# A change to a kernel

A Trainium2 kernel in Tile. Each change is traced through the code before it is run; then its result is given, and at the end why.

## The inputs

From the reference program:

~~~python
D_MODEL = 1024
BATCH = 1
SEQ = 512
DEPTH = 2
DEC_BATCH = 8
DEC_SEQ = 1
PAST_LEN = 1024
PAGE_SIZE = 128
RET_HEADS = 4
RET_DK = 64
RET_DV = 128
RET_CHUNK = 128
ATT_HEADS = 4
KV_HEADS = 2
HEAD_DIM = 64
WINDOW = 128
ATT_BLOCK = 128
CONV_CH = 256
CONV_K = 31
FFN_DIM = 2816
EPS = 1e-6
NEG_INF = -1e30
SPLITS = (RET_HEADS * RET_DK, RET_HEADS * RET_DK, RET_HEADS * RET_DV, RET_HEADS * RET_DV,
          ATT_HEADS * HEAD_DIM, KV_HEADS * HEAD_DIM, KV_HEADS * HEAD_DIM, 2 * CONV_CH)
IN_DIM = sum(SPLITS)
MIX_DIM = RET_HEADS * RET_DV + ATT_HEADS * HEAD_DIM + CONV_CH
kernel_name = 'hymba_style_retention_swa_conformer_step'
_drawn_inputs = setup_inputs
def setup_inputs(seed: int = 0) -> dict:
    key = jax.random.key(seed)
    ks = iter(jax.random.split(key, 32))
    f32 = jnp.float32
    def nrm(shape, scale):
        return jax.random.normal(next(ks), shape, f32) * scale
    def gain(shape):
        return 1.0 + nrm(shape, 0.1)
    swa_buf = min(WINDOW, PAST_LEN)
    return {
        'x_prompt': nrm((BATCH, SEQ, D_MODEL), 1.0),
        'x_sample': nrm((DEC_BATCH, DEC_SEQ, D_MODEL), 1.0),
        'state_ret': nrm((DEPTH, DEC_BATCH, RET_HEADS, RET_DK, RET_DV), 0.5),
        'cache_k_win': nrm((DEPTH, DEC_BATCH, swa_buf, KV_HEADS, HEAD_DIM), 1.0),
        'cache_v_win': nrm((DEPTH, DEC_BATCH, swa_buf, KV_HEADS, HEAD_DIM), 1.0),
        'state_conv': nrm((DEPTH, DEC_BATCH, CONV_K - 1, CONV_CH), 0.5),
        'ffn1_norm': gain((DEPTH, D_MODEL)),
        'ffn1_wg': nrm((DEPTH, D_MODEL, FFN_DIM), D_MODEL ** -0.5),
        'ffn1_wu': nrm((DEPTH, D_MODEL, FFN_DIM), D_MODEL ** -0.5),
        'ffn1_wd': nrm((DEPTH, FFN_DIM, D_MODEL), FFN_DIM ** -0.5),
        'mix_norm': gain((DEPTH, D_MODEL)),
        'w_in': nrm((DEPTH, D_MODEL, IN_DIM), D_MODEL ** -0.5),
        'ret_norm_g': gain((DEPTH, RET_HEADS, RET_DV)),
        'q_norm_g': gain((DEPTH, HEAD_DIM)),
        'k_norm_g': gain((DEPTH, HEAD_DIM)),
        'sinks': nrm((DEPTH, ATT_HEADS), 0.5),
        'conv_w': nrm((DEPTH, CONV_K, CONV_CH), CONV_K ** -0.5),
        'conv_b': nrm((DEPTH, CONV_CH), 0.02),
        'conv_ln_g': gain((DEPTH, CONV_CH)),
        'conv_ln_b': nrm((DEPTH, CONV_CH), 0.02),
        'conv_pw': nrm((DEPTH, CONV_CH, CONV_CH), CONV_CH ** -0.5),
        'w_out': nrm((DEPTH, MIX_DIM, D_MODEL), MIX_DIM ** -0.5),
        'ffn2_norm': gain((DEPTH, D_MODEL)),
        'ffn2_wg': nrm((DEPTH, D_MODEL, FFN_DIM), D_MODEL ** -0.5),
        'ffn2_wu': nrm((DEPTH, D_MODEL, FFN_DIM), D_MODEL ** -0.5),
        'ffn2_wd': nrm((DEPTH, FFN_DIM, D_MODEL), FFN_DIM ** -0.5),
    }
def setup_inputs(seed=0):
    import zlib
    import numpy as np
    out = dict(_drawn_inputs(seed))
    spreads = {}
    factors = {'q_norm_g': 3.873, 'sinks': 8.0, 'conv_b': 3.648, 'conv_ln_b': 7.222}
    for name, (base, spread) in spreads.items():
        noise = np.random.default_rng([zlib.crc32(name.encode()), seed]).standard_normal(out[name].shape)
        drawn = base * np.exp(spread * noise) if base else spread * noise
        out[name] = __import__('jax').numpy.asarray(drawn.astype(out[name].dtype))
    for name, factor in factors.items():
        out[name] = (out[name] * factor).astype(out[name].dtype)
    return out
~~~

## The kernel

This version passes the check below. Parts that the changes do not touch are left out, as marked.

~~~python
import math
from contextlib import ExitStack
import numpy as np
import concourse.bass as bass
import concourse.tile as tile
from concourse import mybir
from concourse._compat import with_exitstack
F32 = mybir.dt.float32
F32R = mybir.dt.float32r
AF = mybir.ActivationFunctionType
ALU = mybir.AluOpType
AX = mybir.AxisListType
DEPTH, D, SEQ, NB = 2, 1024, 512, 8
KD = D // 128
NT = SEQ + NB
HN = NT // 2
FFN = 2816
NF = FFN // 128
NG = 2
GF = NF // NG
CK = 31
EPS = 1e-6
UNIT = 2 * NT
CT = 8
LNEXP, SILU = "natural_log_exp_and_others", "silu_and_others"
P_OFF, P_COLS = {}, 0
# ... lines 27 to 32 left out
C_OFF, C_COLS = {}, 0
# ... lines 34 to 39 left out
def shape_constants():
    c = np.zeros((128, C_COLS), np.float64)
    def put(name, a):
        a = np.asarray(a, np.float64)
        a = a.reshape(a.shape[0], -1)
        c[: a.shape[0], C_OFF[name] : C_OFF[name] + a.shape[1]] = a
# ... lines 46 to 48 left out
    p = np.arange(128)
    put("ident", np.eye(128))
    j, i = p[:, None, None], p[None, None, :]
    put("decT", np.where(i >= j, 0.125 * np.exp(-lg[None, :, None] * (j + 1)), 0.0))
    head = 2 * np.arange(2)[None, :] + (p // 64)[:, None]
    put("qdec", np.exp(lg[head][:, :, None] * (i + 1)))
    put("kdec", 0.125 * np.exp(lg[None, :] * (127 - p[:, None])))
    put("cd", np.exp(lg[head] * 128))
    put("gs", np.exp(lg[head]))
    dist = p[:, None, None] + 128 - np.arange(256)[None, None, :]
    put("bias", np.where((dist >= 0) & (dist < 128), -slope[None, :, None] * dist, -1e30))
    r = np.arange(32)
    put("bias32", -slope[r // 8][:, None] * (127 - p[None, :]))
    put("diag32", (r % 8)[:, None] == np.arange(8)[None, :])
    put("pmask", np.broadcast_to(np.arange(8)[None, :, None] == (r % 8)[None, None, :], (128, 8, 32)))
    put("blk64", ((p // 64)[:, None] == (p // 64)[None, :]) / 64.0)
    return c.astype(np.float32)
INPROJ = (
    "CA0", "CG0", "CA1", "CG1", "AQ0", "AQ1", "AK0", "AV0", "RV0", "RV1", "RV2", "RV3",
    "RK0", "RK1", "RQ0", "RQ1", "RG0", "RG1", "RG2", "RG3",
)
OUT_A, OUT_B = ("A0", "A1"), ("R0", "R1", "R2", "R3", "C0", "C1")
@with_exitstack
def step_kernel(ctx: ExitStack, tc: tile.TileContext, io: dict):
    nc = tc.nc
    def pool(name, bufs, **kw):
        return ctx.enter_context(tc.tile_pool(name=name, bufs=bufs, **kw))
    const = pool("const", 1)
    wraw = pool("wraw", 3)
    wspl = pool("wspl", 3)
    units = pool("units", 20)
    work = pool("work", 6)
    small = pool("small", 1)
    psum = pool("psum", 4, space=bass.MemoryType.PSUM)
    dram = pool("dram", 2, space=bass.MemoryType.DRAM)
    x = const.tile([128, KD, NT], F32, name="x")
    xh = const.tile([128, KD, NT], F32R, name="xh")
    xl = const.tile([128, KD, NT], F32R, name="xl")
    acc = const.tile([128, NT], F32, name="acc")
    R = const.tile([128, NT], F32, name="R")
    Rd = const.tile([128, 2, NT], F32, name="Rd")
    par = const.tile([128, DEPTH, P_COLS], F32, name="par")
    cc = const.tile([128, C_COLS], F32, name="cc")
    epst = const.tile([128, 1], F32, name="epst")
    ones = {}
    def cst(name, *shape):
        n = int(np.prod(shape))
        a = cc[:, C_OFF[name] : C_OFF[name] + n]
        if len(shape) == 2:
            a = a.rearrange("p (a b) -> p a b", a=shape[0])
        return a
    def prm(l, name, i=0, n=1):
        o = P_OFF[name] + i
        return par[:, l, o : o + n]
    ident = cst("ident", 128)
    def v2(t):
        return t.rearrange("p (a b) -> p a b", a=2)
    def unit(dt=F32):
        return units.tile([128, UNIT], dt, tag="m", name="m")
    def wt(name, n=NT, dt=F32, bufs=None):
        return work.tile([128, n], dt, tag="t", name=name)
    def ptile():
        return psum.tile([128, 2, 512], F32, tag="o", name="o")
    NCH = io["w"].shape[0]
    raw, spl, at, pending = {}, {}, [0], []
    def ensure_load(i):
        if i < NCH and i not in raw:
            t = wraw.tile([128, CT * 128], F32, tag="w", name="w")
            nc.sync.dma_start(t, io["w"][i])
            raw[i] = t
    def split_hi(i):
        if i < NCH and i not in spl:
            ensure_load(i)
            t, raw[i] = raw[i], None
            h = wspl.tile([128, CT * 128], F32R, tag="wh", name="wh")
            lo = wspl.tile([128, CT * 128], F32R, tag="wl", name="wl")
            nc.scalar.copy(h, t)
            spl[i] = (h, lo)
            pending.append((h, lo, t))
    def split_lo():
        while pending:
            h, lo, t = pending.pop(0)
            nc.vector.tensor_sub(lo, t, h.bitcast(F32))
    def next_tile(ahead=True):
        i, c = divmod(at[0], CT)
        if c == 0 and ahead:
            for j in (i, i + 1, i + 2):
                split_hi(j)
            split_lo()
            ensure_load(i + 3)
            ensure_load(i + 4)
        at[0] += 1
        s = slice(c * 128, (c + 1) * 128)
        return spl[i][0][:, s], spl[i][1][:, s]
    def mm3(o, w, vh, vl, first, last):
        for i, (a, b) in enumerate(((w[0], vl), (w[0], vh), (w[1], vh))):
            for s in range(2):
                nc.tensor.matmul(
                    o[:, s, :HN], lhsT=a, rhs=b[:, s * HN : (s + 1) * HN],
                    start=first and i == 0, stop=last and i == 2,
                )
    act = [None]
    def table(name):
        if act[0] != name:
            nc.scalar.preload_act_table_set(name)
            act[0] = name
    def split(h, lo, src):
        nc.scalar.copy(h, src)
        nc.vector.tensor_sub(lo, src, h.bitcast(F32))
    def colsum(o, w, parts):
        for i, v in enumerate(parts):
            for s in range(2):
                nc.tensor.matmul(
                    o[:, s, :HN], lhsT=w, rhs=v[:, s * HN : (s + 1) * HN],
                    start=i == 0, stop=i == len(parts) - 1,
                )
    def rsqrt(out, o, fill=None, n=0):
        m = o[:, :, :HN]
        y0, t = wt("y0"), wt("nt")
        table(LNEXP)
        nc.scalar.activation(v2(y0), m, AF.Ln, bias=epst)
        nc.scalar.activation(y0, y0, AF.Exp, scale=-0.5)
        nc.scalar.activation(t, y0, AF.Square, scale=math.sqrt(0.5))
        if fill:
            fill(n)
        nc.vector.scalar_tensor_tensor(v2(t), m, epst[:, :1], v2(t), op0=ALU.add, op1=ALU.mult)
        nc.vector.scalar_tensor_tensor(out, t, 1.5, y0, op0=ALU.subtract, op1=ALU.mult, reverse0=True)
    def prep(l, gain, k):
        g = prm(l, gain, k)
        nc.scalar.activation(xh[:, k], x[:, k], AF.Copy, scale=g)
        nc.vector.scalar_tensor_tensor(
            xl[:, k], x[:, k], g, xh[:, k].bitcast(F32), op0=ALU.mult, op1=ALU.subtract
        )
        if k == 0:
            nc.scalar.activation(acc, x[:, k], AF.Square)
        else:
            s = wt("sq")
            nc.scalar.activation(s, x[:, k], AF.Square)
            nc.vector.tensor_add(acc, acc, s)
    def norm():
        ah, al = wt("ah", dt=F32R), wt("al", dt=F32R)
        split(ah, al, acc)
        o = ptile()
        colsum(o, ones[1024], (ah, al))
        rsqrt(R, o)
# ... lines 194 to 222 left out
    def mix(l, after):
        cq = []
        def fill(n):
            split_lo()
            for _ in range(min(n, len(cq))):
                cq.pop(0)()
        def two(t):
            return t[:, :UNIT].rearrange("p (c t) -> p c t", c=2)
        conv = {}
        def conv_setup(c):
            u = unit()
            ub = u[:, : 30 + SEQ]
            us = u[:, 30 + SEQ : 30 + SEQ + NB * CK].rearrange("p (b t) -> p b t", b=NB)
            nc.gpsimd.memset(ub[:, :30], 0.0)
            nc.gpsimd.dma_start(us[:, :, :30], io["s_conv"][l, c])
            conv["u", c] = ub, us
        def conv_a(c, o):
            if c == 0:
                conv["y"] = two(unit())
            conv_setup(c)
            a = wt("ca")
            nc.vector.scalar_tensor_tensor(v2(a), o[:, :, :HN], 0.5, v2(R), op0=ALU.mult, op1=ALU.mult)
            conv["a", c] = a
        def conv_g(c, o):
            g = wt("cg")
            ub, us = conv["u", c]
            a = conv.pop(("a", c))
            nc.vector.tensor_mul(v2(g), o[:, :, :HN], v2(R))
            table(SILU)
            nc.scalar.activation(g, g, AF.Tanh, scale=0.5)
            nc.vector.scalar_tensor_tensor(ub[:, 30:], g[:, :SEQ], 1.0, a[:, :SEQ], op0=ALU.add, op1=ALU.mult)
            nc.vector.scalar_tensor_tensor(us[:, :, 30], g[:, SEQ:], 1.0, a[:, SEQ:], op0=ALU.add, op1=ALU.mult)
            nc.gpsimd.dma_start(io["o_convp"][l, c], ub[:, SEQ:])
            nc.gpsimd.dma_start(io["o_convs"][l, c], us[:, :, 1:])
        def conv_tap(c, j):
            w = prm(l, "conv_w", c * CK + j)
            ub, y = conv["u", c][0], conv["y"][:, c, :SEQ]
            if j == 0:
                nc.vector.tensor_scalar(y, ub[:, :SEQ], w, prm(l, "conv_b", c), op0=ALU.mult, op1=ALU.add)
            else:
                nc.vector.scalar_tensor_tensor(y, ub[:, j : j + SEQ], w, y, op0=ALU.mult, op1=ALU.add)
        def conv_sample(c):
            t = wt("cs")[:, : NB * CK].rearrange("p (b t) -> p b t", b=NB)
            w = prm(l, "conv_w", c * CK, CK).unsqueeze(1).to_broadcast([128, NB, CK])
            y = conv["y"][:, c, SEQ:]
            nc.vector.tensor_mul(t, conv["u", c][1], w)
            nc.vector.reduce_sum(y, t, axis=AX.X)
            nc.vector.tensor_scalar(y, y, prm(l, "conv_b", c), None, op0=ALU.add)
        def conv_mean():
            y = conv["y"]
            conv["hl"] = hi, lo = two(unit(F32R)), two(unit(F32R))
            split(hi, lo, y)
            o = ptile()
            colsum(o, ones[256], [hi[:, 0], hi[:, 1], lo[:, 0], lo[:, 1]])
            yc = conv["yc"] = two(unit())
            for c in range(2):
                nc.vector.tensor_sub(v2(yc[:, c]), v2(y[:, c]), o[:, :, :HN])
            nc.scalar.activation(y, yc, AF.Square)
            split(hi, lo, y)
        def conv_norm():
            y, yc = conv["y"], conv["yc"]
            hi, lo = conv["hl"]
# ... lines 285 to 288 left out
            for c in range(2):
                nc.vector.tensor_mul(y[:, c], yc[:, c], r)
                table(SILU)
                nc.scalar.activation(
                    y[:, c], y[:, c], AF.Silu, scale=prm(l, "ln_g", c), bias=prm(l, "ln_b", c)
                )
                split(hi[:, c], lo[:, c], y[:, c])
        def conv_out():
            hi, lo = conv["hl"]
            conv["o"] = two(unit(F32R)), two(unit(F32R))
            for m in range(2):
                o = ptile()
                for k in range(2):
                    s = slice(k * 256 + m * 128, k * 256 + m * 128 + 128)
                    mm3(o, (pw[0][:, s], pw[1][:, s]), hi[:, k], lo[:, k], k == 0, k == 1)
                h_, l_ = (t[:, m] for t in conv["o"])
                nc.scalar.copy(v2(h_), o[:, :, :HN])
                nc.vector.tensor_sub(v2(l_), o[:, :, :HN], v2(h_).bitcast(F32))
        att = {}
        def att_setup():
            att["q"] = two(unit())
            kz = att["k"] = two(unit())
            for v in range(2):
                nc.gpsimd.memset(kz[64 * (1 - v) : 64 * (2 - v), v], 0.0)
            knew = att["knew"] = unit()[:, :1024].rearrange("p (b j) -> p b j", b=NB)
            vnew = att["vnew"] = unit()[:, :1024].rearrange("p (b j) -> p b j", b=NB)
            nc.gpsimd.dma_start(knew[:, :, :127], io["c_k"][l][:, :, 1:])
            nc.gpsimd.dma_start(vnew[:127], io["c_v"][l][:, 1:].rearrange("b j c -> j b c"))
            att["v"] = unit()[:, :NT]
            m = att["m"] = unit()
            att["vtk"] = m[:, :512].rearrange("p (c d) -> p c d", c=4)
            nc.gpsimd.memset(m[:, 512:768], 0.0)
            att["o"] = two(unit(F32R)), two(unit(F32R))
        def att_norm(name, o):
            a = wt("az")
            nc.vector.tensor_mul(v2(a), o[:, :, :HN], v2(R))
            s, h_, l_ = wt("asq"), wt("ah", dt=F32R), wt("al", dt=F32R)
            nc.scalar.activation(s, a, AF.Square)
            split(h_, l_, s)
            def rest():
                o = ptile()
                colsum(o, ones[64], (h_, l_))
                r = wt("ar")
                rsqrt(r, o, fill)
                if name == "AK0":
                    for v in range(2):
                        s = slice(64 * v, 64 * v + 64)
                        kz = att["k"][s, v]
                        nc.vector.scalar_tensor_tensor(
                            kz, a[s], prm(l, "k_g")[s], r[s], op0=ALU.mult, op1=ALU.mult
                        )
                        nc.scalar.copy(att["knew"][s, :, 127], kz[:, SEQ:])
                        nc.gpsimd.dma_start(io["o_kp"][l, s], kz[:, SEQ - 128 : SEQ])
                    nc.gpsimd.dma_start(io["o_ks"][l], att["knew"])
                else:
                    q = att["q"][:, int(name[2])]
                    nc.vector.scalar_tensor_tensor(q, a, qg8[:, l : l + 1], r, op0=ALU.mult, op1=ALU.mult)
            att[name] = rest
        def att_v(o):
            av = att["v"]
            nc.vector.tensor_mul(v2(av), o[:, :, :HN], v2(R))
            nc.gpsimd.dma_start(io["o_vp"][l], av[:, SEQ - 128 : SEQ])
            def rest():
                o = ptile()
                for c in range(4):
                    nc.tensor.transpose(o[:, 0, c * 128 : (c + 1) * 128], av[:, c * 128 : (c + 1) * 128], ident)
                nc.tensor.transpose(o[:NB, 1, :128], av[:, SEQ:], ident)
                nc.scalar.copy(att["vtk"].rearrange("p c d -> p (c d)"), o[:, 0])
                vs = small.tile([NB, 128], F32, tag="vs", name="vs")
                nc.scalar.copy(vs, o[:NB, 1, :128])
                nc.gpsimd.dma_start(att["vnew"][127:128], vs)
                nc.gpsimd.dma_start(io["o_vs"][l].rearrange("b j c -> j b c"), att["vnew"])
            att["AV0"] = rest
        def att_scores(n):
            nk = 128 if n == 0 else 256
            k0 = 0 if n == 0 else (n - 1) * 128
            P = unit()[:, : 4 * nk].rearrange("p (h s) -> p h s", h=4)
            att["P", n] = P
            st = small.tile([128, 16], F32, tag="st", name="st")
            mx, ng, den, es = (st[:, 4 * i : 4 * i + 4] for i in range(4))
            sk = prm(l, "sinks", 0, 4)
            o = ptile()
            sc = o.rearrange("p a (b s) -> p (a b) s", b=2)
            for h in range(4):
                v, g = h // 2, h % 2
                nc.tensor.matmul(
                    sc[:, h, :nk], lhsT=att["q"][:, g, n * 128 : (n + 1) * 128], rhs=att["k"][:, v, k0 : k0 + nk],
                    start=True, stop=True,
                )
            nc.vector.tensor_add(P, sc[:, :, :nk], cst("bias", 4, 256)[:, :, 256 - nk :])
            nc.vector.reduce_max(mx, P, axis=AX.X)
            nc.vector.tensor_max(mx, mx, sk)
# ... lines 381 to 391 left out
        def att_turn(n):
            nh = 1 if n == 0 else 2
            P, PT = att.pop(("P", n)), unit()
            att["PT", n] = PT
            o = ptile()
            for h in range(4):
                for s in range(nh):
                    i = h * nh + s
                    nc.tensor.transpose(
                        o[:, i // 4, (i % 4) * 128 : (i % 4 + 1) * 128], P[:, h, s * 128 : (s + 1) * 128], ident
                    )
            nc.scalar.copy(PT[:, : 512 * nh], o.rearrange("p a b -> p (a b)")[:, : 512 * nh])
        def att_values(n):
            nh = 1 if n == 0 else 2
            c0 = max(n - 1, 0)
            PT = att.pop(("PT", n))
            o = ptile()
            for g in range(2):
                for v in range(2):
                    for s in range(nh):
                        i = (2 * v + g) * nh + s
                        nc.tensor.matmul(
                            o[64 * v : 64 * v + 64, 0, g * 128 : (g + 1) * 128],
                            lhsT=att["vtk"][:, c0 + s, 64 * v : 64 * v + 64], rhs=PT[:, i * 128 : (i + 1) * 128],
                            start=s == 0, stop=s == nh - 1,
                        )
            h_, l_ = (t[:, :, n * 128 : (n + 1) * 128] for t in att["o"])
            src = o[:, 0, :256].rearrange("p (g t) -> p g t", g=2)
            nc.scalar.copy(h_, src)
            nc.vector.tensor_sub(l_, src, h_.bitcast(F32))
        def att_sample_q():
            qsm = att["m"][:, 512:768]
            for h in range(4):
                v, g = h // 2, h % 2
                s = slice(64 * v, 64 * v + 64)
                nc.scalar.copy(qsm[s, h * 8 : h * 8 + 232 : 33], att["q"][s, g, SEQ:])
        def att_sample_scores():
            st = small.tile([32, 8], F32, tag="st32", name="st32")
            mx, ng, den, es = (st[:, i : i + 1] for i in range(4))
            p32 = att["p32"] = small.tile([32, 128], F32, tag="p32", name="p32")
            qsm = att["m"][:, 512:768]
            o = ptile()
            for b in range(NB):
                nc.tensor.matmul(
                    o[:32, 0, :128], lhsT=qsm[:, b * 32 : (b + 1) * 32], rhs=att["knew"][:, b],
                    start=b == 0, stop=b == NB - 1,
                )
            nc.vector.tensor_add(p32, o[:32, 0, :128], cst("bias32", 128)[:32])
            nc.vector.reduce_max(mx, p32, axis=AX.X)
            sk = prm(l, "sink32")[:32]
# ... lines 442 to 448 left out
            nc.vector.tensor_scalar(p32, p32, den, None, op0=ALU.mult)
        def att_sample_turn():
            ptm = att["m"][:, 768:1024]
            o = ptile()
            nc.tensor.transpose(o[:, 0, :32], att["p32"], ident[:32, :32])
            nc.vector.tensor_mul(
                ptm.rearrange("p (b r) -> p b r", b=NB),
                o[:, 0, :32].unsqueeze(1).to_broadcast([128, NB, 32]), cst("pmask", 8, 32),
            )
        def att_sample_values():
            ptm = att["m"][:, 768:1024]
            o = ptile()
            for b in range(NB):
                nc.tensor.matmul(
                    o[:32, 0, :128], lhsT=ptm[:, b * 32 : (b + 1) * 32], rhs=att["vnew"][:, b],
                    start=b == 0, stop=b == NB - 1,
                )
            o32 = att["o32"] = small.tile([32, 128], F32, tag="o32", name="o32")
            nc.scalar.copy(o32, o[:32, 0, :128])
        def att_sample_out():
            o32 = att["o32"]
            o = ptile()
            nc.tensor.transpose(o[:, 0, :32], o32, ident[:32, :32])
            for v in range(2):
                s = slice(64 * v, 64 * v + 64)
                src = o[s, 0, 16 * v : 16 * v + 16].rearrange("p (g b) -> p g b", g=2)
                h_, l_ = (t[s, :, SEQ:] for t in att["o"])
                nc.scalar.copy(h_, src)
                nc.vector.tensor_sub(l_, src, h_.bitcast(F32))
        ret = {}
        def ret_setup():
            ret["kT"] = two(unit())
            ret["ktk"] = unit()[:, :1024].rearrange("p (c d) -> p c d", c=4)
            ret["vtk"] = [unit()[:, :1024].rearrange("p (c h v) -> p c h v", c=2, h=4) for _ in range(2)]
            su = small.tile([128, 112], F32, tag="su", name="su")
            ret["vs"] = su[:, :32].rearrange("p (h b) -> p h b", h=4)
            ret["qs"] = su[:, 32:96].rearrange("p (a r) -> p a r", a=2)
            ret["ks"] = su[:, 96:112].rearrange("p (a b) -> p a b", a=2)
            nc.gpsimd.memset(ret["qs"], 0.0)
        def ret_k(a, o):
            kT = ret["kT"][:, a]
            nc.vector.tensor_mul(v2(kT), o[:, :, :HN], v2(R))
            nc.scalar.copy(ret["ks"][:, a], kT[:, SEQ:])
            def rest():
                o = ptile()
                for c in range(4):
                    nc.tensor.transpose(o[:, 0, c * 128 : (c + 1) * 128], kT[:, c * 128 : (c + 1) * 128], ident)
                for e in range(2):
                    h = 2 * a + e
                    nc.vector.tensor_scalar(
                        ret["ktk"][:, :, 64 * h : 64 * h + 64],
                        o[:, 0].rearrange("p (c e d) -> p c e d", c=4, e=2)[:, :, e],
                        cst("kdec", 4)[:, h : h + 1], None, op0=ALU.mult,
                    )
            ret[f"RK{a}"] = rest
        def ret_v(h, o):
            vT = wt("vT")
            nc.vector.tensor_mul(v2(vT), o[:, :, :HN], v2(R))
            nc.scalar.copy(ret["vs"][:, h], vT[:, SEQ:])
            def rest():
                o = ptile()
                for c in range(4):
                    nc.tensor.transpose(o[:, 0, c * 128 : (c + 1) * 128], vT[:, c * 128 : (c + 1) * 128], ident)
                for i in range(2):
                    nc.scalar.copy(
                        ret["vtk"][i][:, :, h], o[:, 0, i * 256 : (i + 1) * 256].rearrange("p (c v) -> p c v", c=2)
                    )
            ret[f"RV{h}"] = rest
        def ret_vs():
            o = ptile()
            nc.tensor.transpose(o[:32, 0, :128], ret["vs"].rearrange("p h b -> p (h b)"), ident)
            vst = small.tile([32, 128], F32, tag="vst", name="vst")
            nc.scalar.copy(vst, o[:32, 0, :128])
            sc = ret["sc"] = dram.tile([32, 128], F32, tag="sc", name="sc")
            nc.gpsimd.dma_start(sc, vst)
        def ret_kv():
            S = ret["S"] = unit()[:, :1024].rearrange("p (c a v) -> p c a v", c=4, a=2)
            kv = [ptile() for _ in range(2)]
            for c in range(4):
                for h in range(4):
                    a, e = divmod(h, 2)
                    nc.tensor.matmul(
                        kv[c // 2][64 * e : 64 * e + 64, c % 2, a * 128 : (a + 1) * 128],
                        lhsT=ret["ktk"][:, c, 64 * h : 64 * h + 64], rhs=ret["vtk"][c // 2][:, c % 2, h],
                        start=True, stop=True,
                    )
            nc.scalar.copy(S[:, 0], kv[0][:, 0, :256].rearrange("p (a v) -> p a v", a=2))
            for c in range(1, 4):
                for a in range(2):
# ... lines 538 to 541 left out
            for e in range(2):
                nc.gpsimd.dma_start(
                    io["o_retp"][l].rearrange("(a e) d v -> e d a v", e=2)[e], S[64 * e : 64 * e + 64, 3]
                )
        def ret_load():
            ret["s0"], ret["vb"] = (
                [unit()[:, :1024].rearrange("p (b v) -> p b v", b=NB) for _ in range(2)] for _ in range(2)
            )
            for a in range(2):
                for e in range(2):
                    h, s = 2 * a + e, slice(64 * e, 64 * e + 64)
                    nc.gpsimd.dma_start(ret["s0"][a][s], io["s_ret"][l, :, h].rearrange("b d v -> d b v"))
                    nc.gpsimd.dma_start(
                        ret["vb"][a][s], ret["sc"][8 * h : 8 * h + 8].partition_broadcast(64)
                    )
        def ret_states(a):
            s0, vb = ret["s0"][a], ret["vb"][a]
            kb = ret["ks"][:, a].unsqueeze(2).to_broadcast([128, NB, 128])
            nc.vector.scalar_tensor_tensor(vb, vb, 0.125, kb, op0=ALU.mult, op1=ALU.mult)
            nc.vector.scalar_tensor_tensor(s0, s0, cst("gs", 2)[:, a : a + 1], vb, op0=ALU.mult, op1=ALU.add)
            for e in range(2):
                nc.gpsimd.dma_start(
                    io["o_rets"][l, :, 2 * a + e].rearrange("b d v -> d b v"), s0[64 * e : 64 * e + 64]
                )
        def ret_q(a, o):
            if a == 0:
                ret["q"] = [two(unit()) for _ in range(2)]
            q = ret["q"][a]
            for e in range(2):
                s = slice(64 * e, 64 * e + 64)
                nc.gpsimd.memset(q[64 * (1 - e) : 64 * (2 - e), e], 0.0)
                nc.vector.tensor_mul(v2(q[s, e]), o[s, :, :HN], v2(Rd[s, a]))
                h = 2 * a + e
                nc.scalar.copy(ret["qs"][s, a, h * 8 : h * 8 + 8], q[s, e, SEQ:])
        def ret_inner(c0):
            if c0 == 0:
                ret["oT"] = [two(unit()) for _ in range(2)]
            o = ptile()
            au = ret["a", c0] = unit()
            for i in range(2):
                t = slice((c0 + i) * 128, (c0 + i + 1) * 128)
                for h in range(4):
                    nc.tensor.matmul(
                        o[:, i, h * 128 : (h + 1) * 128], lhsT=ret["kT"][:, h // 2, t],
                        rhs=ret["q"][h // 2][:, h % 2, t], start=True, stop=True,
                    )
            nc.vector.tensor_mul(
                v2(au[:, :1024]), o, cst("decT", 512).unsqueeze(1).to_broadcast([128, 2, 512])
            )
        def ret_outer(c0):
            o = ptile()
            au = ret.pop(("a", c0))
            for i in range(2):
                c = c0 + i
                t = slice(c * 128, (c + 1) * 128)
                for h in range(4):
                    d = o[:, i, h * 128 : (h + 1) * 128]
                    nc.tensor.matmul(
                        d, lhsT=ret["vtk"][c // 2][:, c % 2, h],
                        rhs=au[:, (i * 4 + h) * 128 : (i * 4 + h + 1) * 128], start=True, stop=c == 0,
                    )
                    if c:
                        nc.tensor.matmul(
                            d, lhsT=ret["S"][:, c - 1, h // 2], rhs=ret["q"][h // 2][:, h % 2, t],
                            start=False, stop=True,
                        )
            for i in range(2):
                t = slice((c0 + i) * 128, (c0 + i + 1) * 128)
                for a in range(2):
                    nc.scalar.copy(
                        ret["oT"][a][:, :, t], o[:, i, a * 256 : (a + 1) * 256].rearrange("p (e t) -> p e t", e=2)
                    )
        def ret_sample():
# ... lines 615 to 621 left out
            so = ret["so"] = small.tile([32, 128], F32, tag="so", name="so")
# ... lines 623 to 627 left out
            nc.vector.reduce_sum(so, dm.rearrange("p b v -> p v b"), axis=AX.X)
        def ret_sample_out():
            o = ptile()
            nc.tensor.transpose(o[:, 0, :32], ret["so"], ident[:32, :32])
            for a in range(2):
                nc.scalar.copy(
                    ret["oT"][a][:, :, SEQ:], o[:, 0, 16 * a : 16 * a + 16].rearrange("p (e b) -> p e b", e=2)
                )
        def ret_square(h):
            s = wt("rsq")
            hl = ret["hl", h] = two(unit(F32R))
            nc.scalar.activation(s, ret["oT"][h // 2][:, h % 2], AF.Square)
            split(hl[:, 0], hl[:, 1], s)
        def ret_norm(h):
            oT = ret["oT"][h // 2][:, h % 2]
            hl = ret.pop(("hl", h))
            o = ptile()
            colsum(o, ones[128], (hl[:, 0], hl[:, 1]))
            r = wt("rr")
            rsqrt(r, o, fill)
            nc.vector.scalar_tensor_tensor(oT, oT, prm(l, "ret_g", h), r, op0=ALU.mult, op1=ALU.mult)
        def ret_gate(h, o):
            if h % 2 == 0:
                ret["g", h // 2] = two(unit())
            sg = ret["g", h // 2][:, h % 2]
            nc.vector.tensor_mul(v2(sg), o[:, :, :HN], v2(R))
        def ret_out(h):
            a, e = divmod(h, 2)
            if e == 0:
                ret["o", a] = two(unit(F32R)), two(unit(F32R))
            sg = ret["g", a][:, e]
            table(SILU)
            nc.scalar.activation(sg, sg, AF.Silu)
            nc.vector.tensor_mul(sg, sg, ret["oT"][a][:, e])
            h_, l_ = ret["o", a]
            split(h_[:, e], l_[:, e], sg)
        pwr = wt("pwr")[:, :512]
        nc.sync.dma_start(pwr, io["pw"][l])
        pw = (const.tile([128, 512], F32R, tag="pwh", name="pwh"), const.tile([128, 512], F32R, tag="pwl", name="pwl"))
        split(pw[0], pw[1], pwr)
        def late(d, n):
            d[n]()
        def do(f, *a):
            return lambda: f(*a)
        todo = {
            1: [do(fill, 1)],
            2: [do(fill, 4)],
            3: [do(fill, 4)],
            4: [do(fill, 5)],
            5: [do(late, att, "AQ0"), do(fill, 1)],
            6: [do(late, att, "AQ1"), do(fill, 1)],
            7: [do(late, att, "AK0"), att_sample_q, do(fill, 1)],
            8: [do(att_scores, 0), do(late, att, "AV0"), do(fill, 3)],
            9: [do(att_scores, 1), do(late, ret, "RV0"), do(att_turn, 0), do(fill, 2)],
            10: [do(att_scores, 2), do(att_values, 0), do(att_turn, 1), do(late, ret, "RV1"), do(fill, 3)],
            11: [do(att_scores, 3), do(att_values, 1), do(att_turn, 2), do(late, ret, "RV2"), do(fill, 4)],
            12: [do(late, ret, "RV3"), ret_vs, att_sample_scores, do(fill, 4), do(att_values, 2), do(att_turn, 3), ret_load, do(fill, 3)],
            13: [do(late, ret, "RK0"), do(att_values, 3), att_sample_turn, do(fill, 5)],
            14: [do(late, ret, "RK1"), att_sample_values, do(ret_states, 0), do(fill, 1)],
            15: [ret_kv, att_sample_out, do(ret_states, 1), do(fill, 2)],
            16: [do(ret_inner, 0), do(ret_inner, 2), do(fill, 6), ret_sample, do(fill, 2)],
            17: [do(ret_outer, 0), do(ret_outer, 2), do(fill, 6), ret_sample_out] + [do(ret_square, h) for h in range(4)],
            18: [do(fill, 99), conv_mean, do(ret_norm, 0), do(ret_norm, 1)],
            19: [do(ret_norm, 2), do(ret_norm, 3), conv_norm],
        }
        for i, name in enumerate(INPROJ):
            o = ptile()
            for k in range(KD):
                mm3(o, next_tile(False), xh[:, k], xl[:, k], k == 0, k == KD - 1)
            kind, n = name[:2], int(name[2])
            j = at[0] // CT
# ... lines 699 to 701 left out
            if i == 0:
                norm()
                for a in range(2):
                    nc.vector.tensor_mul(
                        Rd[:, a, :SEQ].rearrange("p (c t) -> p c t", c=4), R[:, :SEQ].rearrange("p (c t) -> p c t", c=4),
                        cst("qdec", 2, 128)[:, a].unsqueeze(1).to_broadcast([128, 4, 128]),
                    )
                    nc.vector.tensor_copy(Rd[:, a, SEQ:], R[:, SEQ:])
            if kind == "CA":
                conv_a(n, o)
            elif kind == "CG":
                conv_g(n, o)
                cq += [lambda c=n, j=j: conv_tap(c, j) for j in range(CK)]
                cq.append(lambda c=n: conv_sample(c))
            elif kind in ("AQ", "AK"):
                if name == "AQ0":
                    att_setup()
                att_norm(name, o)
# ... lines 720 to 730 left out
                ret_gate(n, o)
            for f in todo.get(i, []):
                f()
            fill(0)
        def part(name):
            j = int(name[1])
            h_, l_ = {"A": lambda: att["o"], "R": lambda: ret["o", j // 2], "C": lambda: conv["o"]}[name[0]]()
            return h_[:, j % 2], l_[:, j % 2]
        def w_out(names, m):
            o = ptile()
            for i, n in enumerate(names):
                mm3(o, next_tile(), *part(n), i == 0, i == len(names) - 1)
            nc.vector.tensor_add(v2(x[:, m]), v2(x[:, m]), o[:, :, :HN])
        steps = {0: [do(ret_out, 0)], 1: [do(ret_out, 1)], 2: [do(ret_out, 2)], 3: [do(ret_out, 3)], 5: [conv_out]}
        for m in range(KD):
            w_out(OUT_A, m)
            for f in steps.get(m, []):
                f()
        for m in range(KD):
            w_out(OUT_B, m)
            after(m)
    ctx.enter_context(tc.manual_schedule())
    nc.vector.memset(epst, EPS)
    nc.sync.dma_start(par, io["par"])
    for k in range(KD):
        nc.sync.dma_start(x[:, k], io["x"][k])
        if k == 1:
            ensure_load(0)
    nc.scalar.dma_start(cc, io["cc"])
    split_hi(0)
    split_lo()
    for k in range(KD):
        prep(0, "ffn1_norm", k)
    onef = const.tile([128, 128], F32, name="onef")
    for n in (1024, 256, 128):
        nc.vector.memset(onef, 1.0 / n)
        ones[n] = const.tile([128, 128], F32R, tag=f"one{n}", name=f"one{n}")
        nc.vector.tensor_copy(ones[n], onef)
    ones[64] = const.tile([128, 128], F32R, tag="one64", name="one64")
    nc.vector.tensor_copy(ones[64], cst("blk64", 128))
    qg8 = const.tile([128, DEPTH], F32, name="qg8")
# ... lines 772 to 780 left out
def host_arrays(i):
# ... lines 782 to 786 left out
    def cols(w):
        n, k, m = w.shape
        return w.reshape(n, k // 128, 128, m // 128, 128).transpose(0, 3, 2, 1, 4)
# ... lines 790 to 799 left out
    rq, rk, rv, rg, aq, ak, av, ca, cg = np.split(w, [256, 512, 1024, 1536, 1792, 1920, 2048, 2304], axis=2)
    aq = aq.reshape(DEPTH, D, 2, 2, 64).transpose(0, 1, 3, 2, 4).reshape(DEPTH, D, 256)
    by = dict(RQ=rq, RK=rk, RV=rv, RG=rg, AQ=aq, AK=ak, AV=av, CA=ca, CG=cg)
# ... lines 803 to 805 left out
    att = w[:, 512:768].reshape(DEPTH, 2, 2, 64, D).transpose(0, 2, 1, 3, 4).reshape(DEPTH, 256, D)
# ... lines 807 to 820 left out
    def feat(v):
        return v.reshape(DEPTH, -1, 128).transpose(2, 0, 1)
    def rows(v, n):
        return np.broadcast_to(v[None], (128, DEPTH, n))
    sink32 = np.tile(np.repeat(f["sinks"], 8, axis=1), (1, 4)).T[:, :, None]
    par = dict(
        ffn1_norm=feat(f["ffn1_norm"]), mix_norm=feat(f["mix_norm"]), ffn2_norm=feat(f["ffn2_norm"]),
        ret_g=f["ret_norm_g"].transpose(2, 0, 1),
        q_g=np.tile(f["q_norm_g"], (1, 2)).T[:, :, None], k_g=np.tile(f["k_norm_g"], (1, 2)).T[:, :, None],
# ... lines 830 to 840 left out
OUTS = dict(
# ... lines 842 to 845 left out
def kernel(**inputs):
# ... lines 847 to 849 left out
    arrays = host_arrays(inputs)
    io = {}
    for n, a in arrays.items():
        io[n] = nc.dram_tensor(f"in_{n}", a.shape, mybir.dt.from_np(a.dtype), kind="ExternalInput").ap()
    for n, s in OUTS.items():
        io[n] = nc.dram_tensor(f"out_{n}", s, F32, kind="ExternalOutput").ap()
    with tile.TileContext(nc) as tc:
        step_kernel(tc, io)
    r = _run(nc, [{f"in_{n}": a for n, a in arrays.items()}], core_ids=[0])
    o = {n: np.asarray(r.results[0][f"out_{n}"]) for n in OUTS}
    y = o["y"].reshape(D, NT).T
    c = np.ascontiguousarray
    return (
        c(y[:SEQ]).reshape(1, SEQ, D),
        c(y[SEQ:]).reshape(NB, 1, D),
        o["o_retp"].reshape(DEPTH, 1, 4, 64, 128),
        o["o_rets"],
        c(o["o_kp"].transpose(0, 2, 1)).reshape(DEPTH, 1, 128, 2, 64),
        c(o["o_ks"].transpose(0, 2, 3, 1)).reshape(DEPTH, NB, 128, 2, 64),
        c(o["o_vp"].transpose(0, 2, 1)).reshape(DEPTH, 1, 128, 2, 64),
        o["o_vs"].reshape(DEPTH, NB, 128, 2, 64),
        c(o["o_convp"].reshape(DEPTH, 256, 30).transpose(0, 2, 1)).reshape(DEPTH, 1, 30, 256),
        c(o["o_convs"].reshape(DEPTH, 256, NB, 30).transpose(0, 2, 3, 1)),
    )
~~~

## The check

Each version is built for the chip and then run in the instruction-level simulator with its race detector on. The run must end, and the outputs must be finite and agree with the reference within bounds. A version can fail by a data race, a semaphore race, a deadlock, NaN or inf, wrong values, a read of memory that it has not written, or a refusal by the build. The simulator fills memory that was never written with NaN and refuses most reads of bytes that still belong to an earlier tile. Tile gives a tile its slot at its first write; tiles of one tag take their slots in the order in which the code first writes them, while other ready work may be reordered; a deadlock over slots is found when the kernel is built.

## Change 1, to the kernel above

~~~diff
--- before.py
+++ after.py
@@ -64,10 +64,10 @@
     put("blk64", ((p // 64)[:, None] == (p // 64)[None, :]) / 64.0)
     return c.astype(np.float32)
 INPROJ = (
-    "CA0", "CG0", "CA1", "CG1", "AQ0", "AQ1", "AK0", "AV0", "RV0", "RV1", "RV2", "RV3",
-    "RK0", "RK1", "RQ0", "RQ1", "RG0", "RG1", "RG2", "RG3",
+    "CA0", "CG0", "CA1", "CG1", "RV0", "RV1", "RV2", "RV3", "RK0", "RK1", "RQ0", "RQ1",
+    "AQ0", "AQ1", "AK0", "AV0", "RG0", "RG1", "RG2", "RG3",
 )
-OUT_A, OUT_B = ("A0", "A1"), ("R0", "R1", "R2", "R3", "C0", "C1")
+OUT_A, OUT_B = ("R0", "R1", "R2", "R3"), ("A0", "A1", "C0", "C1")
 @with_exitstack
 def step_kernel(ctx: ExitStack, tc: tile.TileContext, io: dict):
     nc = tc.nc
@@ -310,24 +310,23 @@
             kz = att["k"] = two(unit())
             for v in range(2):
                 nc.gpsimd.memset(kz[64 * (1 - v) : 64 * (2 - v), v], 0.0)
+        def att_load():
             knew = att["knew"] = unit()[:, :1024].rearrange("p (b j) -> p b j", b=NB)
             vnew = att["vnew"] = unit()[:, :1024].rearrange("p (b j) -> p b j", b=NB)
             nc.gpsimd.dma_start(knew[:, :, :127], io["c_k"][l][:, :, 1:])
             nc.gpsimd.dma_start(vnew[:127], io["c_v"][l][:, 1:].rearrange("b j c -> j b c"))
-            att["v"] = unit()[:, :NT]
             m = att["m"] = unit()
             att["vtk"] = m[:, :512].rearrange("p (c d) -> p c d", c=4)
             nc.gpsimd.memset(m[:, 512:768], 0.0)
-            att["o"] = two(unit(F32R)), two(unit(F32R))
         def att_norm(name, o):
             a = wt("az")
             nc.vector.tensor_mul(v2(a), o[:, :, :HN], v2(R))
-            s, h_, l_ = wt("asq"), wt("ah", dt=F32R), wt("al", dt=F32R)
+            s, hl = wt("asq"), two(unit(F32R))
             nc.scalar.activation(s, a, AF.Square)
-            split(h_, l_, s)
+            split(hl[:, 0], hl[:, 1], s)
             def rest():
                 o = ptile()
-                colsum(o, ones[64], (h_, l_))
+                colsum(o, ones[64], (hl[:, 0], hl[:, 1]))
                 r = wt("ar")
                 rsqrt(r, o, fill)
                 if name == "AK0":
@@ -345,15 +344,19 @@
                     nc.vector.scalar_tensor_tensor(q, a, qg8[:, l : l + 1], r, op0=ALU.mult, op1=ALU.mult)
             att[name] = rest
         def att_v(o):
-            av = att["v"]
-            nc.vector.tensor_mul(v2(av), o[:, :, :HN], v2(R))
-            nc.gpsimd.dma_start(io["o_vp"][l], av[:, SEQ - 128 : SEQ])
+            av = att["v"] = unit()[:, :NT]
+            nc.scalar.copy(v2(av), o[:, :, :HN])
+            nc.vector.tensor_mul(av[:, SEQ:], av[:, SEQ:], R[:, SEQ:])
             def rest():
                 o = ptile()
                 for c in range(4):
                     nc.tensor.transpose(o[:, 0, c * 128 : (c + 1) * 128], av[:, c * 128 : (c + 1) * 128], ident)
                 nc.tensor.transpose(o[:NB, 1, :128], av[:, SEQ:], ident)
-                nc.scalar.copy(att["vtk"].rearrange("p c d -> p (c d)"), o[:, 0])
+                for c in range(4):
+                    nc.scalar.activation(
+                        att["vtk"][:, c], o[:, 0, c * 128 : (c + 1) * 128], AF.Copy, scale=rt[:, c : c + 1]
+                    )
+                nc.gpsimd.dma_start(io["o_vp"][l], att["vtk"][:, 3])
                 vs = small.tile([NB, 128], F32, tag="vs", name="vs")
                 nc.scalar.copy(vs, o[:NB, 1, :128])
                 nc.gpsimd.dma_start(att["vnew"][127:128], vs)
@@ -415,6 +418,8 @@
                             lhsT=att["vtk"][:, c0 + s, 64 * v : 64 * v + 64], rhs=PT[:, i * 128 : (i + 1) * 128],
                             start=s == 0, stop=s == nh - 1,
                         )
+            if n == 0:
+                att["o"] = two(unit(F32R)), two(unit(F32R))
             h_, l_ = (t[:, :, n * 128 : (n + 1) * 128] for t in att["o"])
             src = o[:, 0, :256].rearrange("p (g t) -> p g t", g=2)
             nc.scalar.copy(h_, src)
@@ -476,6 +481,18 @@
                 nc.scalar.copy(h_, src)
                 nc.vector.tensor_sub(l_, src, h_.bitcast(F32))
         ret = {}
+        rk = small.tile([128, 20], F32, tag="rt", name="rt")
+        rt, kdr = rk[:, :4], rk[:, 4:].rearrange("p (c h) -> p c h", c=4)
+        def token_scales():
+            o = ptile()
+            for c in range(4):
+                nc.tensor.transpose(
+                    o[:, 0, 32 * c : 32 * c + 32], R[:32, c * 128 : (c + 1) * 128], ident[:32, :32]
+                )
+            nc.vector.tensor_copy(rt, o[:, 0, :128].rearrange("p (c r) -> p c r", c=4)[:, :, 0])
+            nc.vector.tensor_mul(
+                kdr, rt.unsqueeze(2).to_broadcast([128, 4, 4]), cst("kdec", 4).unsqueeze(1).to_broadcast([128, 4, 4])
+            )
         def ret_setup():
             ret["kT"] = two(unit())
             ret["ktk"] = unit()[:, :1024].rearrange("p (c d) -> p c d", c=4)
@@ -487,31 +504,29 @@
             nc.gpsimd.memset(ret["qs"], 0.0)
         def ret_k(a, o):
             kT = ret["kT"][:, a]
-            nc.vector.tensor_mul(v2(kT), o[:, :, :HN], v2(R))
-            nc.scalar.copy(ret["ks"][:, a], kT[:, SEQ:])
+            nc.scalar.copy(v2(kT), o[:, :, :HN])
+            nc.vector.tensor_mul(ret["ks"][:, a], kT[:, SEQ:], R[:, SEQ:])
             def rest():
                 o = ptile()
                 for c in range(4):
                     nc.tensor.transpose(o[:, 0, c * 128 : (c + 1) * 128], kT[:, c * 128 : (c + 1) * 128], ident)
-                for e in range(2):
-                    h = 2 * a + e
-                    nc.vector.tensor_scalar(
-                        ret["ktk"][:, :, 64 * h : 64 * h + 64],
-                        o[:, 0].rearrange("p (c e d) -> p c e d", c=4, e=2)[:, :, e],
-                        cst("kdec", 4)[:, h : h + 1], None, op0=ALU.mult,
-                    )
+                nc.vector.tensor_mul(
+                    ret["ktk"][:, :, 128 * a : 128 * a + 128].rearrange("p c (e d) -> p c e d", e=2),
+                    o[:, 0].rearrange("p (c e d) -> p c e d", c=4, e=2),
+                    kdr[:, :, 2 * a : 2 * a + 2].unsqueeze(3).to_broadcast([128, 4, 2, 64]),
+                )
             ret[f"RK{a}"] = rest
         def ret_v(h, o):
             vT = wt("vT")
-            nc.vector.tensor_mul(v2(vT), o[:, :, :HN], v2(R))
-            nc.scalar.copy(ret["vs"][:, h], vT[:, SEQ:])
+            nc.scalar.copy(v2(vT), o[:, :, :HN])
+            nc.vector.tensor_mul(ret["vs"][:, h], vT[:, SEQ:], R[:, SEQ:])
             def rest():
                 o = ptile()
                 for c in range(4):
                     nc.tensor.transpose(o[:, 0, c * 128 : (c + 1) * 128], vT[:, c * 128 : (c + 1) * 128], ident)
-                for i in range(2):
-                    nc.scalar.copy(
-                        ret["vtk"][i][:, :, h], o[:, 0, i * 256 : (i + 1) * 256].rearrange("p (c v) -> p c v", c=2)
+                for c in range(4):
+                    nc.scalar.activation(
+                        ret["vtk"][c // 2][:, c % 2, h], o[:, 0, c * 128 : (c + 1) * 128], AF.Copy, scale=rt[:, c : c + 1]
                     )
             ret[f"RV{h}"] = rest
         def ret_vs():
@@ -585,9 +600,11 @@
                         o[:, i, h * 128 : (h + 1) * 128], lhsT=ret["kT"][:, h // 2, t],
                         rhs=ret["q"][h // 2][:, h % 2, t], start=True, stop=True,
                     )
-            nc.vector.tensor_mul(
-                v2(au[:, :1024]), o, cst("decT", 512).unsqueeze(1).to_broadcast([128, 2, 512])
-            )
+            for i in range(2):
+                nc.vector.scalar_tensor_tensor(
+                    au[:, i * 512 : (i + 1) * 512], o[:, i], rt[:, c0 + i : c0 + i + 1], cst("decT", 512),
+                    op0=ALU.mult, op1=ALU.mult,
+                )
         def ret_outer(c0):
             o = ptile()
             au = ret.pop(("a", c0))
@@ -652,15 +669,11 @@
             sg = ret["g", h // 2][:, h % 2]
             nc.vector.tensor_mul(v2(sg), o[:, :, :HN], v2(R))
         def ret_out(h):
-            a, e = divmod(h, 2)
-            if e == 0:
-                ret["o", a] = two(unit(F32R)), two(unit(F32R))
-            sg = ret["g", a][:, e]
+            sg = ret["g", h // 2][:, h % 2]
             table(SILU)
             nc.scalar.activation(sg, sg, AF.Silu)
-            nc.vector.tensor_mul(sg, sg, ret["oT"][a][:, e])
-            h_, l_ = ret["o", a]
-            split(h_[:, e], l_[:, e], sg)
+            nc.vector.tensor_mul(sg, sg, ret["oT"][h // 2][:, h % 2])
+            split(xh[:, h], xl[:, h], sg)
         pwr = wt("pwr")[:, :512]
         nc.sync.dma_start(pwr, io["pw"][l])
         pw = (const.tile([128, 512], F32R, tag="pwh", name="pwh"), const.tile([128, 512], F32R, tag="pwl", name="pwl"))
@@ -670,25 +683,25 @@
         def do(f, *a):
             return lambda: f(*a)
         todo = {
-            1: [do(fill, 1)],
+            1: [token_scales, do(fill, 1)],
             2: [do(fill, 4)],
-            3: [do(fill, 4)],
+            3: [do(fill, 3)],
             4: [do(fill, 5)],
-            5: [do(late, att, "AQ0"), do(fill, 1)],
-            6: [do(late, att, "AQ1"), do(fill, 1)],
-            7: [do(late, att, "AK0"), att_sample_q, do(fill, 1)],
-            8: [do(att_scores, 0), do(late, att, "AV0"), do(fill, 3)],
-            9: [do(att_scores, 1), do(late, ret, "RV0"), do(att_turn, 0), do(fill, 2)],
-            10: [do(att_scores, 2), do(att_values, 0), do(att_turn, 1), do(late, ret, "RV1"), do(fill, 3)],
-            11: [do(att_scores, 3), do(att_values, 1), do(att_turn, 2), do(late, ret, "RV2"), do(fill, 4)],
-            12: [do(late, ret, "RV3"), ret_vs, att_sample_scores, do(fill, 4), do(att_values, 2), do(att_turn, 3), ret_load, do(fill, 3)],
-            13: [do(late, ret, "RK0"), do(att_values, 3), att_sample_turn, do(fill, 5)],
-            14: [do(late, ret, "RK1"), att_sample_values, do(ret_states, 0), do(fill, 1)],
-            15: [ret_kv, att_sample_out, do(ret_states, 1), do(fill, 2)],
-            16: [do(ret_inner, 0), do(ret_inner, 2), do(fill, 6), ret_sample, do(fill, 2)],
-            17: [do(ret_outer, 0), do(ret_outer, 2), do(fill, 6), ret_sample_out] + [do(ret_square, h) for h in range(4)],
-            18: [do(fill, 99), conv_mean, do(ret_norm, 0), do(ret_norm, 1)],
-            19: [do(ret_norm, 2), do(ret_norm, 3), conv_norm],
+            5: [do(late, ret, "RV0"), do(fill, 5)],
+            6: [do(late, ret, "RV1"), do(fill, 6)],
+            7: [do(late, ret, "RV2"), do(fill, 6)],
+            8: [do(late, ret, "RV3"), ret_vs, do(fill, 5), ret_load],
+            9: [do(late, ret, "RK0"), do(fill, 4)],
+            10: [do(late, ret, "RK1"), do(fill, 1), do(ret_states, 0)],
+            11: [ret_kv, do(fill, 2), do(ret_states, 1)],
+            12: [do(ret_inner, 0), do(ret_inner, 2), do(fill, 3), ret_sample, do(fill, 2)],
+            13: [do(late, att, "AQ0"), do(ret_outer, 0), do(ret_outer, 2), do(fill, 2), ret_sample_out] + [do(ret_square, h) for h in range(4)],
+            14: [do(late, att, "AQ1"), att_load, do(ret_norm, 0)],
+            15: [do(late, att, "AK0"), att_sample_q, do(ret_norm, 1)],
+            16: [do(att_scores, 0), do(late, att, "AV0"), do(ret_norm, 2), do(fill, 2)],
+            17: [do(att_scores, 1), do(att_turn, 0), do(ret_norm, 3), do(fill, 1)],
+            18: [do(att_scores, 2), do(att_values, 0), do(att_turn, 1), do(fill, 99)],
+            19: [do(att_scores, 3), do(att_values, 1), do(att_turn, 2), att_sample_scores, conv_mean] + [do(ret_out, h) for h in range(4)],
         }
         for i, name in enumerate(INPROJ):
             o = ptile()
@@ -734,14 +747,19 @@
             fill(0)
         def part(name):
             j = int(name[1])
-            h_, l_ = {"A": lambda: att["o"], "R": lambda: ret["o", j // 2], "C": lambda: conv["o"]}[name[0]]()
-            return h_[:, j % 2], l_[:, j % 2]
+            h_, l_ = (xh, xl) if name[0] == "R" else (att if name[0] == "A" else conv)["o"]
+            return h_[:, j], l_[:, j]
         def w_out(names, m):
             o = ptile()
             for i, n in enumerate(names):
                 mm3(o, next_tile(), *part(n), i == 0, i == len(names) - 1)
             nc.vector.tensor_add(v2(x[:, m]), v2(x[:, m]), o[:, :, :HN])
-        steps = {0: [do(ret_out, 0)], 1: [do(ret_out, 1)], 2: [do(ret_out, 2)], 3: [do(ret_out, 3)], 5: [conv_out]}
+        steps = {
+            0: [do(att_values, 2), do(att_turn, 3), att_sample_turn],
+            1: [do(att_values, 3), att_sample_values, conv_norm],
+            2: [att_sample_out],
+            5: [conv_out],
+        }
         for m in range(KD):
             w_out(OUT_A, m)
             for f in steps.get(m, []):
@@ -866,7 +884,7 @@
         o["o_rets"],
         c(o["o_kp"].transpose(0, 2, 1)).reshape(DEPTH, 1, 128, 2, 64),
         c(o["o_ks"].transpose(0, 2, 3, 1)).reshape(DEPTH, NB, 128, 2, 64),
-        c(o["o_vp"].transpose(0, 2, 1)).reshape(DEPTH, 1, 128, 2, 64),
+        o["o_vp"].reshape(DEPTH, 1, 128, 2, 64),
         o["o_vs"].reshape(DEPTH, NB, 128, 2, 64),
         c(o["o_convp"].reshape(DEPTH, 256, 30).transpose(0, 2, 1)).reshape(DEPTH, 1, 30, 256),
         c(o["o_convs"].reshape(DEPTH, 256, NB, 30).transpose(0, 2, 3, 1)),
~~~

### Trace

1. The diff, in order.
 - `INPROJ`, `OUT_A`, `OUT_B`: order of projections and output groups.
 - `att_setup` splits off `att_load` (units knew, vnew, m).
 - `att_norm`: two `work` tiles become one F32R unit `hl`.
 - `att_v`: raw copy into a unit, only columns SEQ: times R; `vtk` scaled by `rt`; `o_vp` now from `vtk[:, 3]`.
 - `att_values`: `att["o"]` created at n == 0.
 - New `small` tile `rk` (tag rt, 80 bytes) and `token_scales`.
 - `ret_k`, `ret_v`, `ret_inner`: R moved from evacuation to per-token scales.
 - `ret_out`: writes `xh`/`xl`; `part` reads them.
 - `todo`, `steps`: new order. `kernel`: no transpose of o_vp.

2. Does the weight stream follow the new order? The packing lines of host_arrays are left out. The kernel consumes tiles in `INPROJ`, then `OUT_A`, `OUT_B` order, and `by = dict(RQ=rq, ...)` keys columns by the same two-letter kinds. Nothing printed shows a hard-coded order, and no fault can rest on this.

3. `token_scales` at i = 1: is R written? `norm()` runs at i == 0. `colsum` with the constant matrix makes every partition of R equal, so a transpose of `R[:32, c*128:(c+1)*128]` with `ident[:32, :32]` gives [128, 32] whose column 0 is R[c*128+p]. The four outputs fill columns 0..127 of one bank. The copy takes [128, 4] from `[:, :, 0]`, so rt[p, c] = R of token 128c+p. `kdr` is [128, 4, 4] over (c, h), both inputs broadcast to that shape. The first reader of `rt` outside `token_scales` is RV0's rest at i = 5. Written first.

4. Is each R factor applied exactly once? `ret_v`: raw transpose has tokens on partitions; `scale=rt[:, c : c + 1]` applies R for v; sample columns are multiplied into `vs`. `ret_k`: `ktk` = k·kdec·R through `kdr[:, :, 2a:2a+2]`; `ks` gets R; `kT` stays raw. `ret_inner` uses raw `kT` as lhsT, so output partitions are key tokens of chunk c0+i, and `rt[:, c0 + i]` times decT restores it; `au[:, i*512:(i+1)*512]` matches the reader's (i*4+h)*128. q keeps `Rd`. For i = 1, c0 = 2: chunk 3, rt column 3. The arithmetic agrees.

5. Legality. The `ktk` product has free dims (4, 2, 64) on all operands: three free dims, fitting the 3-D patterns the Trainium skill gives for the tensor-tensor layout, with partitions apart. It has one PSUM input; the PSUM page allows one. `scalar_tensor_tensor` in `ret_inner` has PSUM in0, an SBUF pointer scalar and SBUF in1. Activation Copy with a [128, 1] scale already appears in `prep`. All SBUF inputs start at partition 0, so the two-quadrant hazard does not arise.

6. Attention order. i = 12: `att_setup` (k memset), AQ0. i = 13: AQ0 rest writes q[:, 0]. i = 14: AQ1 rest, then `att_load`. i = 15: AK0 rest writes `knew[:, :, 127]`, with knew created at 14; `att_sample_q` needs both q halves and m's memset, both earlier. i = 16: scores 0, then AV0 rest writes `vtk`. i = 17: scores 1, turn 0. i = 18: values 0 creates `att["o"]` before `h_, l_`. i = 19: scores 3, values 1, turn 2, sample scores. Step 0: values 2, turn 3; step 1: values 3; step 2: sample out. `OUT_B` reads A0 after all eight m of `OUT_A`. Every producer precedes its reader, and tracked dependencies carry the rest.

7. Retention order. RV rests at 5..8, `ret_vs` then `ret_load` at 8; RK rests at 9, 10. `ret_states(0)` at 10 uses ks[:, 0] from 8; `ret_kv` at 11 has both ktk halves. q is complete at 11, `ret_inner` at 12. Lines of ret_sample are left out; its printed end writes `so`, read at 13. `ret_square` follows `ret_outer` and `ret_sample_out`; norms at 14..17; `ret_out` at 19 after RG3's gate.

8. Does `ret_out` clobber `xh` while projections still read it? Its calls sit in todo[19], after the RG3 matmuls are issued; tile tracking makes the ScalarE write wait for them. `part("R0")` reads xh[:, 0] in `OUT_A` only. `after(m)` can overwrite xh only inside the `OUT_B` loop, whose names are A and C. Closed by `OUT_A = ("R0", ...)`.

9. Unit slots, 20.
 - i = 8: y, u0, u1, kT, vtk×2, s0×2, vb×2 = 10 (u0 ends there, after 35 of 64 fills).
 - i = 11: y, u1, kT, ktk, vtk×2, s0×2, vb1, q×2, S = 12.
 - i = 12: ktk and vb1 gone; k, hl and two au join: y, u1, kT, vtk×2, s0×2, q×2, S, k, hl, au×2 = 14, plus whatever ret_sample takes out of sight.
 - i = 13 after outer: y, u1, k, q, hl, oT×2 = 7, plus four squares = 11; i = 14 adds AK0's hl and att_load's three: 15.
 - i = 19: y, oT×2, g×2, k, q, knew, vnew, m, o×2 = 12, plus P2, PT1, P3 = 15; after turn 2, conv_mean adds hi, lo, yc: at most 17.
 No printed point passes 20.

10. Work slots, 6. At i = 14: az of AQ1 and AK0, with y0, nt, ar = 5. Moving ah/al into units lowers this. RV: two vT at most. Ret norms at 14: one az plus three = 4. Enough.

11. PSUM: four 2-bank slots; `ret_kv` takes two, and each projection's `o` is consumed before todo. `token_scales` runs after `conv_g` used its `o`. Do weight low halves get written where todo[14] and [15] lack a fill? `fill(0)` closes each i, and `rsqrt` calls `fill(0)`, both running `split_lo`. Holds.

12. Conv: the fills in `todo` total 1+4+3+5+5+6+6+5+4+1+2+5+2+2+1 = 52 before 99 at i = 18, so all 64 finish before `conv_mean` at 19. `conv_norm` at step 1, `conv_out` at 5, before `OUT_B`.

13. Outputs: `vtk[:, 3]` is tokens 384..511 by 128 channels, already scaled; reshape to (DEPTH, 1, 128, 2, 64) now needs no transpose. The square DRAM slice fits. Sample `av[:, SEQ:]` is normalised before its transpose.

14. Weighing: no fault in the printed lines. The riskiest new access is `ret_out` writing xh over the projection input, closed by its place after the RG3 matmuls and by R being in `OUT_A`. Residual risk lies in the hidden packing and the unit use inside ret_sample. The forecast is a pass.

Verdict before the run: it passes the check (chance of passing: 88 in 100).

### Result

The version passed the check.

## Why change 1 passed

A near version deadlocked:

~~~text
DeadlockException: Deadlock detected!
Tile w_5368 (needed by I-5369, InstDMACopy from kernel.py::117) is waiting for a slot of tag 'w' (without tag= or offset=, a tile's tag is its name) of pool 'wraw' (bufs=3); all of that tag's slots are held by w_5019, w_5135, w_5277.
Tile ar_5150 (needed by I-5159, InstTensorScalarPtr from kernel.py::175) is waiting for a slot of tag 't' of pool 'work' (bufs=6); all of that tag's slots are held by ah_5140, al_5141, az_5034, az_5137, nt_5152, y0_5151.
[cut]
~~~

From that version to this one (the hunks that bear on the fault; 5 others are left out):

~~~diff
--- before.py
+++ after.py
@@ -311,22 +311,21 @@
             for v in range(2):
                 nc.gpsimd.memset(kz[64 * (1 - v) : 64 * (2 - v), v], 0.0)
+        def att_load():
             knew = att["knew"] = unit()[:, :1024].rearrange("p (b j) -> p b j", b=NB)
             vnew = att["vnew"] = unit()[:, :1024].rearrange("p (b j) -> p b j", b=NB)
             nc.gpsimd.dma_start(knew[:, :, :127], io["c_k"][l][:, :, 1:])
             nc.gpsimd.dma_start(vnew[:127], io["c_v"][l][:, 1:].rearrange("b j c -> j b c"))
-            att["v"] = unit()[:, :NT]
             m = att["m"] = unit()
             att["vtk"] = m[:, :512].rearrange("p (c d) -> p c d", c=4)
             nc.gpsimd.memset(m[:, 512:768], 0.0)
-            att["o"] = two(unit(F32R)), two(unit(F32R))
         def att_norm(name, o):
             a = wt("az")
             nc.vector.tensor_mul(v2(a), o[:, :, :HN], v2(R))
-            s, h_, l_ = wt("asq"), wt("ah", dt=F32R), wt("al", dt=F32R)
+            s, hl = wt("asq"), two(unit(F32R))
             nc.scalar.activation(s, a, AF.Square)
-            split(h_, l_, s)
+            split(hl[:, 0], hl[:, 1], s)
             def rest():
                 o = ptile()
-                colsum(o, ones[64], (h_, l_))
+                colsum(o, ones[64], (hl[:, 0], hl[:, 1]))
                 r = wt("ar")
                 rsqrt(r, o, fill)
~~~

The tightest place is the `work` pool, six slots for tag 't', while one attention norm finishes and the next is waiting.

At i = 13 the code runs `att_norm` for AQ1 and then AQ0's `rest`. In the near version AQ1's squares sat in `work`. Live there were two `az`, AQ1's `ah` and `al`, and `y0` and `nt`: six. `ar` is the seventh. The message prints exactly those six holders. That the pair is AQ0 and AQ1 is likely; the message does not name it.

`ah` and `al` are freed only by AQ1's `colsum`, a projection later. The passing kernel before the change had the same seven, but on TensorE only AK0's projection stood before that `colsum`, so TensorE could likely run ahead and free them. The new order, if the near version had the `todo` of this one, puts `ret_outer` and four `ret_square` calls between, each `ret_square` with an `rsq` from the same tag. The waiting `w` suggests weight splits stuck behind them; the rest is cut and the look-ahead lines are left out.

Now `s, hl = wt("asq"), two(unit(F32R))` holds the squares in `units`. Two `az`, `y0`, `nt` and `ar` make five of six.

The rule is in the message and the stated Tile behaviour: a tile waits for its tag's slot, in order of first write.

The trace in hindsight. The forecast was right. Step 10 decided it: five `work` slots at i = 14, with "Moving ah/al into units lowers this". The same five hold at i = 13, where the near version likely stopped. The step counted slots only; it did not follow what now stands between AQ0's `rest` and AQ1's `colsum`, nor the `rsq` tiles.

The unit counts 10, 12, 14, 11 and 15 and the 52 fills in `todo` come out the same when recounted; 17 is an upper bound, since k, q and knew are last read before `conv_mean`.

Step 2 rested on the left-out packing, step 9 on the left-out part of `ret_sample`. The pass settles both for this build: the outputs agreed and no slot deadlock over `units` arose. Behaviour on a chip is not run.

To carry over. When projections are reordered around deferred norm steps, count every tile of the shared tag that is live across the deferral, including the last output, and check what the new order puts before the read that frees them.
